# Transformer layers with mixed attention, convolution, gated feed-forward and routed experts

A Trainium2 kernel in raw Bass, and a series of changes to it. Each change is traced through the code, then its result is given.

The kernel keeps activations feature-major in SBUF: each tile is 128 features by 256 tokens, and `xT`, `hT`, `yT` and the arena `ar` hold them. Weights stream by DMA into six ring slots of 4096 columns, and each load waits on the token stored in `freed` for its slot. Instructions are collected in one `Queue` per engine; a token is a semaphore and a count, and `emit` turns the tokens of an item into `wait_ge` calls. PE accumulates into eight PSUM banks, and `read[b]` holds the token of the last reader of bank `b`. The 31-tap convolution lets ACT scale shifted views into the buffers of `cbuf` in rotation while Pool, whose queue is serial, adds them into `cv`.

## The inputs

The reference program's inputs, by name, type and shape:

~~~text
x: float32 [1, 256, 1024]
p: float32 [1, 1, 256, 256]
positions: int32 [1, 256]
w_in: float32 [1, 1024, 1952]
g_pre_mix: float32 [1, 1024]
g_q_lat: float32 [1, 256]
w_q_up: float32 [1, 256, 768]
g_kv_lat: float32 [1, 128]
w_kv_up: float32 [1, 128, 1024]
g_grp_sb: float32 [1, 512]
g_grp_mla: float32 [1, 512]
w_o: float32 [1, 1024, 1024]
g_post_mix: float32 [1, 1024]
g_pre_ffn: float32 [1, 1024]
w_up: float32 [1, 1024, 5632]
conv_w: float32 [1, 3, 5632]
conv_b: float32 [1, 5632]
w_down: float32 [1, 2816, 1024]
g_post_ffn: float32 [1, 1024]
w_ple: float32 [1, 256, 1024]
g_ple_gate: float32 [1, 1024]
w_ple_gate: float32 [1, 1024, 1024]
b_ple_gate: float32 [1, 1024]
g_post_ple: float32 [1, 1024]
c_2: float32 [1, 1024]
mod_w_2: float32 [1, 1024, 6144]
mod_b_2: float32 [1, 6144]
norm1_g_2: float32 [1, 1024]
w_in_2: float32 [1, 1024, 1736]
conv_k_2: float32 [1, 31, 256]
conv_b_2: float32 [1, 256]
conv_ln_g_2: float32 [1, 256]
conv_ln_b_2: float32 [1, 256]
q_norm_g_2: float32 [1, 256]
kv_norm_g_2: float32 [1, 128]
w_uq_2: float32 [1, 256, 8, 64]
w_uk_2: float32 [1, 128, 8, 64]
w_uv_2: float32 [1, 128, 8, 64]
pool_w_2: float32 [1, 4, 64, 64]
pool_scale_2: float32 [1, 256]
w_out_2: float32 [1, 1024, 1024]
norm2_g_2: float32 [1, 1024]
router_g_w_2: float32 [1, 1024, 4]
router_g_b_2: float32 [1, 4]
router_e_w_2: float32 [1, 1024, 4, 8]
router_e_b_2: float32 [1, 4, 8]
exp_w1_2: float32 [1, 32, 1024, 512]
exp_w3_2: float32 [1, 32, 1024, 512]
exp_w2_2: float32 [1, 32, 512, 1024]
final_g_2: float32 [1024]
~~~

## The kernel

This version passes the check below. Parts that the changes do not touch are left out, as marked.

~~~python
import math
import concourse.bass as bass
from concourse import mybir
from contextlib import ExitStack
import numpy as np
F32 = mybir.dt.float32
I32 = mybir.dt.int32
ALU = mybir.AluOpType
ACT = mybir.ActivationFunctionType
AX = mybir.AxisListType
S = 256
NE = 32
RING = 6
SLOT = 4096
EPS = 1e-6
BIG = 1e30
GONE = -3.4e38
OUTSIDE = -3.0e38
COLS = [
    ("g_pre_mix", 8), ("g_q_lat", 2), ("g_kv_lat", 1), ("g_grp", 8), ("g_post_mix", 8), ("g_pre_ffn", 8),
    ("conv_w", 132), ("conv_b", 44), ("g_post_ffn", 8), ("g_ple_gate", 8), ("b_ple_gate", 8), ("g_post_ple", 8),
    ("c", 8), ("mod_b", 48), ("norm1_g", 8), ("conv_k2", 62), ("conv_b2", 2), ("ln_g", 2), ("ln_b", 2),
    ("q_norm", 2), ("kv_norm", 1), ("pool_scale", 2), ("norm2_g", 8), ("final_g", 8), ("router_b", 36),
]
COL = {}
NCOLS = 0
# ... lines 27 to 29 left out
CONSTS = [("ident", 128), ("ntri", 128), ("ones", 128), ("rcount", 512), ("freq", 1), ("sign", 1), ("rev", 16), ("iota", 32)]
CON = {}
NCON = 0
# ... lines 33 to 35 left out
STREAMS = ["win", "wqkv", "wo", "wup", "wdown", "wple", "wgate", "modw", "win2", "wsm2", "wout2", "exps"]
class Queue:
    def __init__(self, sem, serial=False):
        self.sem, self.count, self.items, self.serial = sem, 0, [], serial
    def __call__(self, fn, *waits, inc=1):
        if self.serial and self.count:
            waits += ((self.sem, self.count),)
        self.items.append((waits, fn, self.sem if inc else None, 1))
        self.count += 1 if inc else 0
        return (self.sem, self.count)
    def dma(self, fn, sem, value, *waits):
        self.items.append((waits, fn, sem, 16))
        return (sem, value)
    def emit(self, eng):
        seen = {}
        def wait(w):
            if w is None:
                return
            if isinstance(w, list):
                for x in w:
                    wait(x)
                return
            sem, v = w
            if v > seen.get(id(sem), 0):
                eng.wait_ge(sem, v)
                seen[id(sem)] = v
        for waits, fn, sem, by in self.items:
            for w in waits:
                wait(w)
            if fn is None:
                continue
            ins = fn(eng)
            if sem is not None:
                ins.then_inc(sem, by)
def build(nc, A, out, dbg=None):
    with ExitStack() as ctx:
        def sb(name, shape, dt=F32):
            return ctx.enter_context(nc.sbuf_tensor(name, shape, dt))
        def sem(name):
            return ctx.enter_context(nc.semaphore(name))
        ring = sb("ring", [128, RING * SLOT])
        xT = sb("xT", [128, 2048])
        hT = sb("hT", [128, 2048])
        sq = sb("sq", [128, 2048])
        yT = sb("yT", [128, 2048])
        ar = sb("ar", [128, 17408])
        cols = sb("cols", [128, NCOLS])
        con = sb("con", [128, NCON])
        flag = sb("flag", [128, 1], I32)
        rb = sb("rb", [128, 2, S])
        sd = sb("sd", [128, 2, S])
        misc = sb("misc", [128, 384])
        ps = ctx.enter_context(nc.psum_tensor("ps", [128, 8, 512], F32))
        pe, act, dve = (Queue(sem(f"s_{n}")) for n in ("pe", "act", "dve"))
        pool = Queue(sem("s_pool"), serial=True)
        sp = Queue(None)
        s_ring = [sem(f"s_ring{i}") for i in range(RING)]
        s_out = sem("s_out")
        def load(name, dst, src):
            return sp.dma(lambda e: e.dma_start(dst, src), sem(f"s_{name}"), 16)
        def col(name, k=0, n=1):
            o = COL[name][0] + k
            return cols[:, o:o + n]
        def cn(name):
            o, n = CON[name]
            return con[:, o:o + n]
        def tile(buf, k, o=0):
            return buf[:, o + k * S:o + (k + 1) * S]
        def bank(b, lo=0, hi=512):
            return ps[:, b, lo:hi]
        uses = [0] * RING
        freed = [None] * RING
        turn = [0]
        class Slot:
            def __init__(self, src, n):
                i = turn[0] % RING
                turn[0] += 1
                self.i = i
                uses[i] += 1
                dst = ring[:, i * SLOT:i * SLOT + n]
                self.ready = sp.dma(lambda e: e.dma_start(dst, src), s_ring[i], 16 * uses[i], freed[i])
            def ap(self, lo, n):
                return ring[:, self.i * SLOT + lo:self.i * SLOT + lo + n]
            def free(self, token):
                freed[self.i] = token
        def stream(name, j, n=SLOT):
            return Slot(A[name][j][:, 0:n], n)
        read = [None] * 8
        nextb = [0]
        def take():
            b = nextb[0] % 8
            nextb[0] += 1
            return b
        def mm(o, l, r, start, stop, *waits, inc=0):
            return pe(lambda e: e.matmul(o, l, r, start=start, stop=stop, skip_group_check=True), *waits, inc=inc)
        def chain(o, pairs, *waits, first=True):
            n = len(pairs)
            for k, p in enumerate(pairs):
                t = mm(o, p[0], p[1], first and k == 0, k == n - 1, list(waits) if k == 0 else None,
                       p[2] if len(p) > 2 else None, inc=int(k == n - 1))
            return t
        def a_copy(o, i, *w, scale=1.0):
            return act(lambda e: e.activation(o, i, ACT.Copy, scale=scale), *w)
        def a_fn(o, i, f, *w, **kw):
            return act(lambda e: e.activation(o, i, f, **kw), *w)
        def v_copy(o, i, *w):
            return dve(lambda e: e.tensor_copy(o, i), *w)
        def v_tt(o, a, b, op, *w):
            return dve(lambda e: e.tensor_tensor(o, a, b, op), *w)
        def v_ts(o, a, s1, s2, op0, op1, *w):
            if op1 is None:
                return dve(lambda e: e.tensor_scalar(o, a, s1, None, op0), *w)
            return dve(lambda e: e.tensor_scalar(o, a, s1, s2, op0, op1), *w)
        def v_stt(o, a, s, b, op0, op1, *w):
            return dve(lambda e: e.scalar_tensor_tensor(out=o, in0=a, scalar=s, in1=b, op0=op0, op1=op1), *w)
        def p_tt(o, a, b, op, *w):
            return pool(lambda e: e.tensor_tensor(o, a, b, op), *w)
        def dump(name, ap, *waits):
            if dbg is not None:
                tk = sp.dma(lambda e: e.dma_start(dbg[name], ap), sem("sd_" + name), 16, *waits)
                for q in (pe, act, dve, pool):
                    q.items.append(((tk,), None, None, 0))
        d_x = load("x", xT[:, :], A["xT"])
        d_cols = load("cols", cols[:, :], A["cols"])
        d_con = load("con", con[:, :], A["con"])
        pos_i = sq[:, 1024:1024 + S].bitcast(I32)
        d_pos = load("pos", pos_i, A["pos"])
        ident, ntri, ones = cn("ident"), cn("ntri"), cn("ones")
        eps = misc[:, 0:1]
        t_eps = dve(lambda e: e.memset(misc[:, 0:1], EPS))
        t_half = dve(lambda e: e.memset(misc[:, 1:2], 0.0))
        def norm_scale(src, nt, dim, which, *waits):
            t = a_fn(sq[:, 0:nt * S], src, ACT.Square, *waits)
            b = take()
            t = chain(bank(b, 0, S), [(ones, tile(sq, k)) for k in range(nt)], t, read[b], d_con)
            r = rb[:, which, :]
            t = a_fn(sd[:, which, :], bank(b, 0, S), ACT.Sqrt, t, t_eps, bias=eps, scale=1.0 / dim)
            read[b] = t
            return r, dve(lambda e: e.reciprocal(r, sd[:, which, :]), t)
        def apply_norm(dst, src, gain, nt, r, t_r, *waits, at=0):
            out_t = []
            for k in range(nt):
                out_t.append(v_stt(tile(dst, k, at), tile(src, k), gain(k), r, ALU.mult, ALU.mult, t_r, d_cols, *waits))
            return out_t
        class Norm:
            def __init__(self, which, b):
                self.which, self.b, self.n, self.t = which, b, 0, None
                a_fn(misc[:, 2:3], eps, ACT.Sqrt, t_eps)
            def square(self, i, src, *waits):
                return a_fn(sq[:, i * 512:(i + 1) * 512], src, ACT.Square, self.t if i == 0 else None, *waits)
            def add(self, i, tok):
                for n in range(2):
                    k = 2 * i + n
                    self.t = mm(bank(self.b, 0, S), ones, tile(sq, k), k == 0, k == 7, tok, read[self.b] if k == 0 else None,
                                d_con, inc=int(n == 1))
            def end(self):
                r, d = rb[:, self.which, :], sd[:, self.which, :]
                read[self.b] = t = a_fn(d, bank(self.b, 0, S), ACT.Sqrt, self.t, t_eps, bias=eps, scale=1.0 / 1024)
                return r, dve(lambda e: e.reciprocal(r, d), t)
        def residual(src_banks, gain, r, t_r, nb):
            nx = Norm(1, nb)
            out = []
            for i, b in enumerate(src_banks):
                for n in range(2):
                    t = v_stt(tile(yT, 2 * i + n), bank(b, n * S, n * S + S), gain(2 * i + n), r, ALU.mult, ALU.mult, t_r, d_cols)
                read[b] = t
                o, y = xT[:, i * 512:(i + 1) * 512], yT[:, i * 512:(i + 1) * 512]
                t = p_tt(o, o, y, ALU.add, t)
                out.append(t)
                nx.add(i, nx.square(i, o, t))
            return out, nx.end()
# ... lines 207 to 212 left out
        R = slice(64, 96)
# ... lines 214 to 219 left out
        MAGIC = 12582912.0
# ... lines 221 to 235 left out
        th = apply_norm(hT, xT, lambda k: col("g_pre_mix", k), 8, r, t_r)
        def tiles_of(w, m, nt=8, ncol=512, width=128, src=None, toks=None, at=0):
            src, toks = (hT, th) if src is None else (src, toks)
            return [(w.ap(k * ncol + m, width), tile(src, k, at), toks[k]) for k in range(nt)]
# ... lines 240 to 288 left out
        t_kmr = pool(lambda e: e.tensor_copy(
            ar[R, km:km + 2048].rearrange("p (h t) -> p h t", t=S),
            ar[R, rt:rt + S].rearrange("p (o t) -> p o t", o=1).broadcast_to([32, 8, S])), t_kr)
        def pair(buf, i, n=768):
            return ar[:, buf + (i % 2) * 768:buf + (i % 2) * 768 + n]
        def strict(ap, *w):
            v = ap.rearrange("p (h n) -> p h n", n=384)
            ts = []
            for h in range(2):
                x = v[:, h, :].rearrange("p (c t) -> p c t", t=128)[:, 0:3:2, :]
                ts.append(pool(lambda e, x=x: e.affine_select(out=x, in_=x, pattern=[[0, 2], [1, 128]], base=-1,
                               channel_multiplier=-1, compare_op=ALU.is_ge, fill=0.0), *w))
            return ts
        OB = (6, 7)
        def weighted(i, src, v, t_src, t_vv, obank):
            for par in range(2):
                h = 2 * i + par
                o = ps[64 * par:64 * par + 64, obank, (i % 2) * S:(i % 2) * S + S]
                mm(o, ar[:, v + 64 * h:v + 64 * h + 64], src[:, par * 384:par * 384 + 256], True, False,
                   t_src, t_vv, read[obank] if i % 2 == 0 else None)
                t = mm(o[:, 128:256], ar[:, v + 512 + 64 * h:v + 512 + 64 * h + 64], src[:, par * 384 + 256:par * 384 + 384],
                       False, True, inc=1)
            return t
        def two(b):
            return ps[:, b:b + 2, 0:384]
        def as2(ap):
            return ap.rearrange("p (h n) -> p h n", n=384)
        z_done, c_done, w_done, pv_done, exp_done = {}, {}, {}, {}, {}
# ... lines 317 to 352 left out
        def mod_slot(j):
# ... lines 354 to 365 left out
            t_mod.append(t)
            read[mb] = t = v_tt(mod[:, 4 * j:4 * j + 4], ps[:, mb, 0:4], col("mod_b", 4 * j, 4), ALU.add, t, d_cols)
            t_mod.append(t)
        nones = misc[:, 128:256]
        t_no = dve(lambda e: e.memset(misc[:, 128:256], -1.0))
        t_sps = {}
        for i in range(6):
# ... lines 373 to 376 left out
                sb_weights(i - 1, [t_sps[i - 1], t_no, d_con])
            mod_slot(2 * i + 1)
            if i >= 2:
                j = i - 2
                pv_done[j] = weighted(j, pair(wT, j), vS, w_done[j], t_v, OB[j // 2])
        t_osb = []
        for j in range(2):
            read[OB[j]] = a_copy(oT[:, 512 * j:512 * j + 512], bank(OB[j]), pv_done[2 * j + 1])
            t_osb.append(read[OB[j]])
        dump("o_sb", oT[:, 0:1024], t_osb)
        nextb[0] = 0
        r, t_r = norm_scale(lat[:, 0:512], 2, 256, 0, t1, t_osb)
        t_qn = apply_norm(ar, lat, lambda k: col("g_q_lat", k), 2, r, t_r, at=qn)
        r, t_r = norm_scale(lat[:, 512:768], 1, 128, 1, tk)
        t_kvn = v_stt(ar[:, kvn:kvn + S], lat[:, 512:768], col("g_kv_lat"), r, ALU.mult, ALU.mult, t_r)
        w = stream("wqkv", 0, 3072)
        SWP, KVU = 768, 2048
        t_qm, t_km = [], []
        for i in range(4):
            b, b2 = take(), take()
            for par in range(2):
                h = 2 * i + par
                chain(ps[0:96, b, par * S:par * S + S],
                      [(w.ap(k * 1024 + 96 * h, 96), tile(ar, k, qn), t_qn[k]) for k in range(2)], w.ready, read[b])
                t = chain(ps[R, b2, par * S:par * S + S],
                          [(w.ap(k * 1024 + SWP + 32 * h, 32), tile(ar, k, qn)) for k in range(2)], read[b2])
            q2 = ar[:, qm + 512 * i:qm + 512 * i + 512]
            tq1 = a_copy(q2[0:64, :], ps[0:64, b, :], t)
            x1 = q2[R, :].rearrange("p (h t) -> p h t", t=S)
            o = rt + 2 * S
            x2 = ar[R, o:o + 512].rearrange("p (h t) -> p h t", t=S)
# ... lines 408 to 427 left out
        w.free(t)
        def softmax_heads(score_pair, mask_pair, scale, v, t_vv, bufs, small):
            sbuf, pbuf = bufs
            turned, done = {}, {}
            ptok = {}
            def part1(i):
                b = 2 * (i % 2)
                t = score_pair(i, b)
                s = pair(sbuf, i)
                t = mask_pair(i, b, s, t, turned.get(i - 2))
                m = small[:, (i % 2) * 16:(i % 2) * 16 + 16]
                s2 = as2(s)
                t1 = dve(lambda e: e.tensor_reduce(m[:, 0:2], s2[:, :, 0:128], AX.X, ALU.max), t, ptok.get(i - 2))
                t2 = dve(lambda e: e.tensor_reduce(m[:, 2:4], s2[:, :, 128:384], AX.X, ALU.max), t)
                t3 = v_ts(m[:, 4:8], m[:, 0:4], -scale, None, ALU.mult, None, t1, t2)
                te = []
                for par in range(2):
                    for lo, hi, c in ((0, 128, par), (128, 384, 2 + par)):
                        x = s[:, par * 384 + lo:par * 384 + hi]
                        te.append(a_fn(x, x, ACT.Exp, t3, bias=m[:, 4 + c:5 + c], scale=scale,
                                       accum_out=m[:, 8 + c:9 + c]))
                t4 = dve(lambda e: e.reciprocal(m[:, 12:16], m[:, 8:12]), te)
                tn = []
                for par in range(2):
                    for lo, hi, c in ((0, 128, par), (128, 384, 2 + par)):
                        x = s[:, par * 384 + lo:par * 384 + hi]
                        tn.append(v_ts(x, x, m[:, 12 + c:13 + c], None, ALU.mult, None, t4))
                ptok[i] = tn
            def part2(i):
                b = 4
                s = pair(sbuf, i)
                for par in range(2):
                    for n, lo in ((0, 0), (1, 128), (2, 256)):
                        x = s[:, par * 384 + lo:par * 384 + lo + 128]
                        o = ps[:, b + par, n * 128:n * 128 + 128]
                        t = pe(lambda e, x=x, o=o: e.transpose(o, x, ident), ptok[i], read[b], read[b + 1],
                               inc=int(par == 1 and n == 2))
                turned[i] = t
                p = pair(pbuf, i)
                read[b] = read[b + 1] = a_copy(as2(p), two(b), t, done.get(i - 2))
                return read[b]
            for i in range(6):
                if i < 4:
                    part1(i)
                if 1 <= i < 5:
                    turned[10 + i - 1] = part2(i - 1)
                if i >= 2:
                    j = i - 2
                    done[j] = weighted(j, pair(pbuf, j), v, turned[10 + j], t_vv, OB[j // 2])
            return done
        def mla_scores(i, b):
            for par in range(2):
                h = 2 * i + par
                q, k = qm + S * h, km + S * h
                mm(ps[:, b + par, 0:128], ar[0:96, q:q + 128], ar[0:96, k:k + 128], True, True,
                   t_qm, t_km, t_kmr, read[b], read[b + 1])
                t = mm(ps[:, b + par, 128:384], ar[0:96, q + 128:q + 256], ar[0:96, k:k + 256], True, True, inc=1)
            return t
        def mla_mask(i, b, s, t, t_free):
            t = a_copy(as2(s), two(b), t, t_free)
            read[b] = read[b + 1] = t
            ts = []
            for par in range(2):
                x = s[:, par * 384:par * 384 + 384].rearrange("p (c t) -> p c t", t=128)[:, 0:3:2, :]
                ts.append(pool(lambda e, x=x: e.affine_select(out=x, in_=x, pattern=[[0, 2], [-1, 128]], base=0,
                               channel_multiplier=1, compare_op=ALU.is_ge, fill=OUTSIDE), t))
            return ts
        small = misc[:, 16:48]
        done = softmax_heads(mla_scores, mla_mask, 96 ** -0.5, vm, t_vm, (sA, wT), small)
        t_om = []
        for j in range(2):
            read[OB[j]] = a_copy(oT[:, 1024 + 512 * j:1024 + 512 * j + 512], bank(OB[j]), done[2 * j + 1])
            t_om.append(read[OB[j]])
        dump("o_mla", oT[:, 1024:2048], t_om)
        nextb[0] = 0
        r, t_r = norm_scale(oT[:, 0:1024], 4, 512, 0, t_osb)
        tg = apply_norm(hT, hT, lambda k: col("g_grp", k), 4, r, t_r)
        r, t_r = norm_scale(oT[:, 1024:2048], 4, 512, 1, t_om)
        for k in range(4, 8):
            tg.append(v_stt(tile(hT, k), tile(hT, k), col("g_grp", k), r, ALU.mult, ALU.mult, t_r))
        def project(name, src, toks, norm=None):
            banks, ts, sqd = [], [], None
            for j in range(2):
                w = stream(name, j)
                for i in range(2):
                    b = take()
                    chain(bank(b, 0, S), tiles_of(w, 256 * i, src=src, toks=toks), w.ready, read[b])
                    t = chain(bank(b, S, 512), tiles_of(w, 256 * i + 128, src=src, toks=toks))
                    banks.append(b)
                    ts.append(t)
                    if norm is not None:
                        if sqd is not None:
                            norm.add(2 * j + i - 1, sqd)
                        sqd = norm.square(2 * j + i, bank(b), t)
                w.free(t)
            if norm is not None:
                norm.add(3, sqd)
            return banks, ts
        nm = Norm(0, 7)
        banks, ts = project("wo", hT, tg, nm)
        r, t_r = nm.end()
        t_x, (r, t_r) = residual(banks, lambda k: col("g_post_mix", k), r, t_r, 6)
        dump("x1", xT[:, :], t_x)
        th = apply_norm(hT, xT, lambda k: col("g_pre_ffn", k), 8, r, t_r)
        fT, gv = 0, 5632
        t_f = []
        FB = (0, 1, 4, 5)
        conv_prev = [None, None]
        for j in range(11):
            w = stream("wup", j)
            bufs = []
            for half in range(2):
                b = FB[(2 * j + half) % 4]
                chain(bank(b, 0, S), tiles_of(w, 256 * half), w.ready, read[b])
                t = chain(bank(b, S, 512), tiles_of(w, 256 * half + 128))
                o = gv + 1024 * (j % 2) + 512 * half
                yu = []
                for i in range(2):
                    f = 2 * j + i + 22 * half
                    y, u = ar[:, o + S * i:o + S * i + S], ps[:, b, S * i:S * i + S]
                    t1 = a_fn(y, u, ACT.Identity, t, conv_prev[j % 2], d_cols, scale=col("conv_w", 88 + f),
                              bias=col("conv_b", f))
                    yu.append((f, y, u))
                t2 = [t1, t1]
                for d in (1, 2):
                    for i, (f, y, u) in enumerate(yu):
                        t2[i] = v_stt(y[:, d:S], u[:, 0:S - d], col("conv_w", 44 * (2 - d) + f), y[:, d:S],
                                      ALU.mult, ALU.add, t2[i])
                t1 = t2
                read[b] = t1
                bufs.append((ar[:, o:o + 512], t1))
            w.free(t)
            (g, tg_), (v, tv_) = bufs
            t1 = a_fn(g, g, ACT.Gelu_apprx_tanh, tg_)
            t1 = v_tt(ar[:, fT + 512 * j:fT + 512 * j + 512], g, v, ALU.mult, t1, tv_)
            conv_prev[j % 2] = t1
            t_f += [t1, t1]
        DB = (4, 5, 6, 7)
        nm, sqd = Norm(0, 0), []
        for j in range(6):
            nk = 4 if j < 5 else 2
            w = stream("wdown", j, nk * 1024)
            for k in range(nk):
                for m in range(8):
                    f = 4 * j + k
                    t = mm(ps[:, DB[m // 2], (m % 2) * S:(m % 2) * S + S], w.ap(k * 1024 + 128 * m, 128), tile(ar, f, fT),
                           f == 0 and m % 2 == 0, f == 21, w.ready, t_f[f], read[DB[m // 2]],
                           inc=int((k == nk - 1 and m == 7) or (f == 21 and m % 2 == 1)))
                    if f == 21 and m % 2 == 1:
                        sqd.append(nm.square(m // 2, bank(DB[m // 2]), t))
            w.free(t)
        for i in range(4):
            nm.add(i, sqd[i])
        r, t_r = nm.end()
        t_x, (r, t_r) = residual(DB, lambda k: col("g_post_ffn", k), r, t_r, 1)
        dump("x2", xT[:, :], t_x)
        th = apply_norm(hT, xT, lambda k: col("g_ple_gate", k), 8, r, t_r)
        pT, eT = 0, 512
        d_p = sp.dma(lambda e: e.dma_start(ar[:, pT:pT + 512], A["pT"]), sem("s_p"), 16, t)
        w = stream("wple", 0, 2048)
        nextb[0] = 0
        t_e = []
        for i in range(4):
            b = take()
            for n in range(2):
                t = chain(bank(b, n * S, n * S + S), [(w.ap(k * 1024 + 256 * i + 128 * n, 128), tile(ar, k, pT)) for k in range(2)],
                          w.ready, d_p, read[b])
            read[b] = a_copy(ar[:, eT + 512 * i:eT + 512 * i + 512], bank(b), t)
            t_e.append(read[b])
        w.free(t)
        nm = Norm(0, 5)
        banks, ts, sqd, tts = [], [], None, []
        for j in range(2):
            w = stream("wgate", j)
            for i in range(2):
# ... lines 603 to 608 left out
                read[b] = t1
                y = yT[:, 512 * c:512 * c + 512]
                t1 = v_tt(y, y, ar[:, eT + 512 * c:eT + 512 * c + 512], ALU.mult, t1, t_e[c])
                tts.append(t1)
                if sqd is not None:
                    nm.add(c - 1, sqd)
                sqd = nm.square(c, y, t1)
            w.free(t)
        nm.add(3, sqd)
        r, t_r = nm.end()
        nx, t_x = Norm(1, 6), []
        for i in range(4):
            for n in range(2):
                k = 2 * i + n
                t = v_stt(tile(yT, k), tile(yT, k), col("g_post_ple", k), r, ALU.mult, ALU.mult, t_r, tts)
            o, y = xT[:, i * 512:(i + 1) * 512], yT[:, i * 512:(i + 1) * 512]
            t = p_tt(o, o, y, ALU.add, t)
            t_x.append(t)
            nx.add(i, nx.square(i, o, t))
        r_x = nx.end()
        dump("x3", xT[:, :], t_x)
        def modulated(part_scale, part_shift, gain, r_x):
            gc = misc[:, 320:328]
            t_g = v_stt(gc, mod[:, 8 * part_scale:8 * part_scale + 8], 1.0, col(gain, 0, 8), ALU.add, ALU.mult, t_mod)
            r, t_r = r_x
            th = apply_norm(hT, xT, lambda k: gc[:, k:k + 1], 8, r, t_r, t_g)
            o = []
            for k in range(8):
                o.append(v_ts(tile(hT, k), tile(hT, k), mod[:, 8 * part_shift + k:8 * part_shift + k + 1], None, ALU.add, None, th[k]))
            return o
        up, cacc, ctmp = 0, 576, 1088
# ... lines 640 to 643 left out
        sA, wT = 13888, 15424
        t_z = pool(lambda e: e.memset(ar[:, up:up + 576], 0.0), t_x)
        t_z2 = pool(lambda e: e.memset(ar[:, kiz:kiz + 512], 0.0), t_x)
        t_z3 = pool(lambda e: e.memset(ar[:, pu:pu + 2176], 0.0), t_x)
        th = modulated(1, 0, "norm1_g", r_x)
        w = stream("win2", 0)
        bv, bg = take(), take()
# ... lines 651 to 662 left out
        for c in range(2):
            t_ca = a_fn(ar[:, cacc + S * c:cacc + S * c + S], upad[:, c, 0:S], ACT.Identity, t_u, d_cols,
                        scale=col("conv_k2", 31 * c), bias=col("conv_b2", c))
        def taps(lo, hi):
            t = t_ca
            for k in range(lo, hi):
                o = ar[:, cbuf[k % 6]:cbuf[k % 6] + 512]
                for c in range(2):
                    t = a_fn(o[:, S * c:S * c + S], upad[:, c, k:k + S], ACT.Copy, t_cp.get(k - 6), scale=col("conv_k2", 31 * c + k))
                t_cp[k] = p_tt(cv, cv, o, ALU.add, t)
            return t_cp[hi - 1]
        taps(1, 9)
        w = stream("win2", 1)
        t_qi = []
        for j in range(2):
            b = take()
            chain(bank(b, 0, S), tiles_of(w, 256 * j), w.ready, read[b])
            t = chain(bank(b, S, 512), tiles_of(w, 256 * j + 128))
            read[b] = a_copy(ar[:, qi + 512 * j:qi + 512 * j + 512], bank(b), t)
            t_qi.append(read[b])
        w.free(t)
        taps(9, 17)
        w = stream("win2", 2)
        bq, bk = take(), take()
        chain(bank(bq, 0, S), tiles_of(w, 0), w.ready, read[bq])
        t1 = chain(bank(bq, S, 512), tiles_of(w, 128))
        chain(bank(bk, 0, S), tiles_of(w, 256), read[bk])
        t = chain(bank(bk, S, 512), tiles_of(w, 384))
        w.free(t)
        read[bq] = t1 = a_copy(yT[:, 0:512], bank(bq), t1)
        tk = a_copy(yT[:, 512:768], bank(bk, 0, S), t)
        a_copy(ar[0:64, kiz:kiz + S], ps[0:64, bk, S:512], t, t_z2)
        read[bk] = t_ki = a_copy(ar[64:128, kiz + S:kiz + 512], ps[64:128, bk, S:512], t, t_z2)
        taps(17, 25)
        w = stream("win2", 3, 8 * 264)
        b = take()
        chain(bank(b, 0, S), tiles_of(w, 0, ncol=264), w.ready, read[b])
        t = chain(bank(b, S, 512), tiles_of(w, 128, ncol=264))
        puv = ar[:, pu:pu + 544].rearrange("p (c t) -> p c t", t=272)
        read[b] = t_pu = a_copy(puv[:, :, 16:272], bank(b).rearrange("p (c t) -> p c t", t=S), t, t_z3)
        b = take()
        for j in range(2):
            t = chain(ps[:, b, 8 * j:8 * j + 8],
                      [(hT[:, k * S + 128 * j:k * S + 128 * j + 128], w.ap(k * 264 + 256, 8), th[k]) for k in range(8)], read[b])
        w.free(t)
        wi = misc[:, 336:352]
        read[b] = t_wi = a_copy(wi, ps[:, b, 0:16], t)
        tcv = taps(25, 31)
        def pview(o, c):
            return ar[:, o:o + 272 * c].rearrange("p (c t) -> p c t", t=272)
        t2 = p_tt(pview(p2, 2)[:, :, 16:272], puv[:, :, 16:272], puv[:, :, 15:271], ALU.add, t_pu)
        t4 = p_tt(pview(p4, 2)[:, :, 16:272], pview(p2, 2)[:, :, 16:272], pview(p2, 2)[:, :, 14:270], ALU.add, t2)
        q4 = pview(p4, 2)[:, 1:2, :]
        t8 = p_tt(pview(p8, 1)[:, :, 16:272], q4[:, :, 16:272], q4[:, :, 12:268], ALU.add, t4)
        q8 = pview(p8, 1)
        t16 = p_tt(pview(p16, 1)[:, :, 16:272], q8[:, :, 16:272], q8[:, :, 8:264], ALU.add, t8)
# ... lines 719 to 773 left out
        UQ, UK, UV, RW = 0, 1024, 2048, 2560
# ... lines 775 to 802 left out
        def dsa_scores(i, b):
            for par in range(2):
                q = qabs + S * (2 * i + par)
                mm(ps[:, b + par, 0:128], ar[:, q:q + 128], ar[:, ckvn:ckvn + 128], True, True,
                   t_qa, t_ckv, read[b], read[b + 1])
                t = mm(ps[:, b + par, 128:384], ar[:, q + 128:q + 256], ar[:, ckvn:ckvn + 256], True, True, inc=1)
            return t
        def dsa_mask(i, b, s, t, t_free):
            m2 = ma.rearrange("p (o n) -> p o n", o=1).broadcast_to([128, 2, 384])
            t = v_tt(as2(s), two(b), m2, ALU.add, t, t_free, t_ma, tcv)
            read[b] = read[b + 1] = t
            return t
        t_mix = []
        def conv_norm():
            b = 6
            t = chain(bank(b, 0, S), [(ones, tile(ar, k, cacc)) for k in range(2)], tcv, read[b])
            read[b] = t = a_copy(rb[:, 0, :], bank(b, 0, S), t, t_cq, scale=1.0 / 256)
            tds = [v_tt(tile(ar, c, cacc), tile(ar, c, cacc), rb[:, 0, :], ALU.subtract, t) for c in range(2)]
            r, t_r = norm_scale(ar[:, cacc:cacc + 512], 2, 256, 1, tds, t_ckv)
            tds = [v_tt(tile(ar, c, cacc), tile(ar, c, cacc), r, ALU.mult, t_r) for c in range(2)]
            for c in range(2):
                t_mix.append(a_fn(tile(yT, c), tile(ar, c, cacc), ACT.Silu, tds[c], t_cq, t_ckv,
                                  scale=col("ln_g", c), bias=col("ln_b", c)))
            dump("y_conv", yT[:, 0:512], t_mix)
        done = softmax_heads(dsa_scores, dsa_mask, 0.125, vd, t_vd, (sA, wT), small)
        t_at = []
        for j in range(2):
            read[OB[j]] = a_copy(yT[:, 512 + 512 * j:1024 + 512 * j], bank(OB[j]), done[2 * j + 1])
            t_at.append(read[OB[j]])
        dump("y_att", yT[:, 512:1536], t_at)
        b = take()
        for c in range(2):
            t = chain(bank(b, S * c, S * c + S), [(pw[:, 128 * c:128 * c + 128], tile(ar, c, pmx), t_pm)], t_rw, read[b])
        for c in range(2):
            t_p = a_fn(tile(yT, 6 + c), bank(b, S * c, S * c + S), ACT.Copy, t, scale=col("pool_scale", c))
        read[b] = t_p
        dump("y_pool", yT[:, 1536:2048], t_p)
        conv_norm()
        nextb[0] = 0
        toks = [t_mix[0], t_mix[1], t_at[0], t_at[0], t_at[1], t_at[1], t_p, t_p]
        banks, ts = project("wout2", yT, toks)
        nx, tt = Norm(1, take()), []
        for i, b in enumerate(banks):
            for n in range(2):
                k = 2 * i + n
                tt.append(v_stt(tile(xT, k), bank(b, n * S, n * S + S), mod[:, 16 + k:17 + k], tile(xT, k), ALU.mult, ALU.add, ts[i], t_mod))
            read[b] = tt[-1]
            nx.add(i, nx.square(i, xT[:, i * 512:(i + 1) * 512], tt))
        r_x = nx.end()
        t_x = tt
        dump("x4", xT[:, :], t_x)
        th = modulated(4, 3, "norm2_g", r_x)
        b = take()
        for j in range(2):
            t = chain(ps[:, b, 36 * j:36 * j + 36],
                      [(hT[:, k * S + 128 * j:k * S + 128 * j + 128], rw[:, 36 * k:36 * k + 36], th[k]) for k in range(8)], read[b], t_rw)
        go = 0
        lg = ar[:, go:go + 72].rearrange("p (j n) -> p j n", n=36)
        rbias = col("router_b", 0, 36).rearrange("p (o n) -> p o n", o=1).broadcast_to([128, 2, 36])
        read[b] = t = v_tt(lg, ps[:, b, 0:72].rearrange("p (j n) -> p j n", n=36), rbias, ALU.add, t, done[3], tt)
        def alloc(n):
            nonlocal go
            o = ar[:, go:go + 2 * n].rearrange("p (j n) -> p j n", n=n)
            go += 2 * n
            return o
        go = 80
        def rmax(x, t):
            m = alloc(1)
            return m, dve(lambda e: e.tensor_reduce(m[:, :, 0], x, AX.X, ALU.max), t)
        def bc(m, n):
            return m.broadcast_to([128, 2, n])
        def softmax_small(x, n, t):
            m, t = rmax(x, t)
            d = alloc(n)
            t = v_tt(d, x, bc(m, n), ALU.subtract, t)
            t = a_fn(d, d, ACT.Exp, t)
            s_ = alloc(1)
            t1 = dve(lambda e: e.tensor_reduce(s_[:, :, 0], d, AX.X, ALU.add), t)
            t1 = dve(lambda e: e.reciprocal(s_, s_), t1)
            return d, v_tt(d, d, bc(s_, n), ALU.mult, t1)
        def first_max(p, n, t):
            m, t = rmax(p, t)
            k = alloc(n)
            t1 = v_tt(k, p, bc(m, n), ALU.is_equal, t)
            rv = cn("rev")[:, 0:n].rearrange("p (o n) -> p o n", o=1).broadcast_to([128, 2, n])
            t1 = v_tt(k, k, rv, ALU.mult, t1)
            m2, t1 = rmax(k, t1)
            return m, k, v_tt(k, k, bc(m2, n), ALU.is_equal, t1)
# ... lines 891 to 919 left out
        G = alloc(32)
        M = alloc(32)
# ... lines 922 to 968 left out
        YB = (4, 5, 6, 7)
# ... lines 970 to 1035 left out
        def add_experts(t):
            tt = []
            for i, b in enumerate(YB):
                for n in range(2):
                    k = 2 * i + n
                    tt.append(v_stt(tile(xT, k), bank(b, n * S, n * S + S), mod[:, 40 + k:41 + k], tile(xT, k),
                                    ALU.mult, ALU.add, t, t_mod))
                read[b] = tt[-1]
            return tt
# ... lines 1045 to 1047 left out
        o_ring = [sem(f"o_ring{i}") for i in range(RING)]
        def overflow(pe, act, dve, sp):
            uses, freed, turn = [0] * RING, [None] * RING, [0]
            def slot(j):
                i = turn[0] % RING
                turn[0] += 1
                uses[i] += 1
                dst = ring[:, i * SLOT:(i + 1) * SLOT]
                return i, sp.dma(lambda e: e.dma_start(dst, A["exps"][j]), o_ring[i], 16 * uses[i], freed[i])
            def omm(o, l, r, start, stop, *waits, inc=0):
                return pe(lambda e: e.matmul(o, l, r, start=start, stop=stop, skip_group_check=True), *waits, inc=inc)
            rd = [None] * 8
            gT, grow, gbc, oa, sl = 1024, 1536, 2048, 2560, 4608
# ... lines 1061 to 1067 left out
            for ex in range(NE):
# ... lines 1069 to 1101 left out
                for k in range(4):
                    i, rdy = slot(12 * (ex // 4) + 8 + k)
                    for m in range(8):
                        o = i * SLOT + 1024 * q + 128 * m
                        a_ = ar[:, oa + 1024 * p + S * k:oa + 1024 * p + S * k + S]
                        t = omm(ps[:, YB[m // 2], (m % 2) * S:(m % 2) * S + S], ring[:, o:o + 128], a_,
                                ex == 0 and k == 0 and m % 2 == 0, ex == NE - 1 and k == 3, rdy, acts[k], inc=int(m == 7))
                    freed[i] = t
                t_a2[p] = t
            for m in range(8):
                o, y, g2 = tile(xT, m), ps[:, YB[m // 2], (m % 2) * S:(m % 2) * S + S], mod[:, 40 + m:41 + m]
                t = dve(lambda e, o=o, y=y, g2=g2: e.scalar_tensor_tensor(out=o, in0=y, scalar=g2, in1=o, op0=ALU.mult,
                                                                          op1=ALU.add), t)
            return t
        ends = [(q.sem, q.count) for q in (pe, act, dve, pool)]
        o_sp = Queue(None)
        t_end = overflow(*others, o_sp)
        o_pe, o_act, o_dve = others
        def branch(mine, over):
            def run(e):
                if mine is not sp:
                    pass
                e.wait_ge(*t_flag)
                reg = e.alloc_register()
                e.reg_load(reg, flag[0:1, 0:1])
                with e.If_ne(reg, 0):
                    for s_, n in ends:
                        e.wait_ge(s_, n)
                    over.emit(e)
                    e.wait_ge(*t_end)
            mine.items.append(((), run, None, 0))
        for mine, over in ((pe, o_pe), (act, o_act), (dve, o_dve), (sp, o_sp)):
            branch(mine, over)
        nextb[0] = 0
        r, t_r = norm_scale(xT[:, :], 8, 1024, 0, tt)
        tt = apply_norm(yT, xT, lambda k: col("final_g", k), 8, r, t_r)
        sp.dma(lambda e: e.dma_start(out, yT[:, :]), s_out, 16, tt)
        total = 16
        block = ctx.enter_context(nc.Block())
        @block.sync
        def _(e):
            sp.emit(e)
            e.wait_ge(s_out, total)
        @block.tensor
        def _(e):
            pe.emit(e)
        @block.vector
        def _(e):
            dve.emit(e)
        @block.scalar
        def _(e):
            act.emit(e)
        @block.gpsimd
        def _(e):
            pool.emit(e)
def _feat(a):
    t, k = a.shape
    return np.ascontiguousarray(a.T.reshape(k // 128, 128, t).transpose(1, 0, 2).reshape(128, -1))
def _rows(w):
    k, n = w.shape
    return w.reshape(k // 128, 128, n).transpose(1, 0, 2)
def _slots(parts):
    out = np.zeros((len(parts), 128, SLOT), np.float32)
    for i, w in enumerate(parts):
        x = _rows(w).reshape(128, -1)
        out[i, :, :x.shape[1]] = x
    return out
def lay_out(I):
    L = {k: np.asarray(v) for k, v in I.items()}
# ... lines 1171 to 1173 left out
    A = {}
# ... lines 1175 to 1177 left out
    def c128(v):
        return v.reshape(-1, 128).T
# ... lines 1180 to 1249 left out
def kernel(**inputs):
# ... lines 1251 to 1254 left out
    for name, a in lay_out(inputs).items():
        a = np.ascontiguousarray(a)
        arrays[f"in_{name}"] = a
        aps[name] = nc.dram_tensor(f"in_{name}", a.shape, mybir.dt.from_np(a.dtype), kind="ExternalInput").ap()
    out = nc.dram_tensor("out_0", (128, 2048), F32, kind="ExternalOutput").ap()
# ... lines 1260 to 1264 left out
~~~

## The check

Each version is built for the chip and then run in the instruction-level simulator with its race detector on. The run must end, and the outputs must be finite and agree with the reference within bounds. A version can fail by a data race (a PSUM bank conflict among them), a semaphore race, a deadlock, NaN or inf, wrong values, a read of memory that it has not written, or a refusal by the build. The simulator fills memory that was never written with NaN and refuses most reads of bytes that still belong to an earlier tile.

## Change 1, to the kernel above

~~~diff
--- before.py
+++ after.py
@@ -4,6 +4,7 @@
 from contextlib import ExitStack
 import numpy as np
 F32 = mybir.dt.float32
+F32R = mybir.dt.float32r
 I32 = mybir.dt.int32
 ALU = mybir.AluOpType
 ACT = mybir.ActivationFunctionType
@@ -75,9 +76,13 @@
             return ctx.enter_context(nc.semaphore(name))
         ring = sb("ring", [128, RING * SLOT])
         xT = sb("xT", [128, 2048])
+        with nc.sbuf_tensor("fr_h", [128, 2048], F32R) as fr_h:
+            pass
         hT = sb("hT", [128, 2048])
         sq = sb("sq", [128, 2048])
         yT = sb("yT", [128, 2048])
+        with nc.sbuf_tensor("fr", [128, 17408], F32R) as fr:
+            pass
         ar = sb("ar", [128, 17408])
         cols = sb("cols", [128, NCOLS])
         con = sb("con", [128, NCON])
@@ -529,50 +534,87 @@
         t_x, (r, t_r) = residual(banks, lambda k: col("g_post_mix", k), r, t_r, 6)
         dump("x1", xT[:, :], t_x)
         th = apply_norm(hT, xT, lambda k: col("g_pre_ffn", k), 8, r, t_r)
-        fT, gv = 0, 5632
+        XH, XL, FH, FL, WP = 0, 2048, 4096, 9728, 15360
+        def split(src, hi, lo, low, *waits):
+            t = a_copy(hi, src, *waits)
+            return low(lo, src, hi.bitcast(F32), ALU.subtract, t)
+        wp_n, wp_free = [0], [None] * 4
+        def weight_parts(src, low, *waits):
+            i = wp_n[0] % 4
+            wp_n[0] += 1
+            buf, o = (fr, WP + 1024 * i) if i < 2 else (fr_h, 1024 * (i - 2))
+            h, l = buf[:, o:o + 512], buf[:, o + 512:o + 1024]
+            return i, h, l, split(src, h, l, low, wp_free[i], tx if i >= 2 else None, *waits)
+        tx = []
+        for k in range(8):
+            tx.append(split(tile(hT, k), tile(fr, k, XH), tile(fr, k, XL), v_tt, th[k], tg))
         t_f = []
         FB = (0, 1, 4, 5)
         conv_prev = [None, None]
+        def activate(j, bs, t):
+            bufs = []
+            for half in range(2):
+                b, o, yu = bs[half], 1024 * (j % 2) + 512 * half, []
+                for i in range(2):
+                    f = 2 * j + i + 22 * half
+                    y, u = yT[:, o + S * i:o + S * i + S], ps[:, b, S * i:S * i + S]
+                    t1 = a_fn(y, u, ACT.Identity, t, conv_prev[j % 2], d_cols, scale=col("conv_w", 88 + f),
+                              bias=col("conv_b", f))
+                    yu.append((f, y, u, t1))
+                t2 = [x[3] for x in yu]
+                yield
+                for d in (1, 2):
+                    for i, (f, y, u, _) in enumerate(yu):
+                        t2[i] = v_stt(y[:, d:S], u[:, 0:S - d], col("conv_w", 44 * (2 - d) + f), y[:, d:S],
+                                      ALU.mult, ALU.add, t2[i])
+                    if d == 1:
+                        yield
+                read[b] = t2
+                bufs.append((yT[:, o:o + 512], t2))
+            (g, tg_), (v, tv_) = bufs
+            t1 = a_fn(g, g, ACT.Gelu_apprx_tanh, tg_)
+            yield
+            t1 = p_tt(g, g, v, ALU.mult, t1, tv_)
+            yield
+            t1 = split(g, fr[:, FH + 512 * j:FH + 512 * j + 512], fr[:, FL + 512 * j:FL + 512 * j + 512], p_tt, t1)
+            conv_prev[j % 2] = t1
+            t_f.extend([t1, t1])
+        behind = None
         for j in range(11):
             w = stream("wup", j)
-            bufs = []
-            for half in range(2):
-                b = FB[(2 * j + half) % 4]
-                chain(bank(b, 0, S), tiles_of(w, 256 * half), w.ready, read[b])
-                t = chain(bank(b, S, 512), tiles_of(w, 256 * half + 128))
-                o = gv + 1024 * (j % 2) + 512 * half
-                yu = []
-                for i in range(2):
-                    f = 2 * j + i + 22 * half
-                    y, u = ar[:, o + S * i:o + S * i + S], ps[:, b, S * i:S * i + S]
-                    t1 = a_fn(y, u, ACT.Identity, t, conv_prev[j % 2], d_cols, scale=col("conv_w", 88 + f),
-                              bias=col("conv_b", f))
-                    yu.append((f, y, u))
-                t2 = [t1, t1]
-                for d in (1, 2):
-                    for i, (f, y, u) in enumerate(yu):
-                        t2[i] = v_stt(y[:, d:S], u[:, 0:S - d], col("conv_w", 44 * (2 - d) + f), y[:, d:S],
-                                      ALU.mult, ALU.add, t2[i])
-                t1 = t2
-                read[b] = t1
-                bufs.append((ar[:, o:o + 512], t1))
+            bs = [FB[(2 * j + half) % 4] for half in range(2)]
+            for k in range(8):
+                i, wh, wl, t_w = weight_parts(w.ap(512 * k, 512), p_tt if k % 4 == 3 else v_tt, w.ready)
+                for m in range(4):
+                    o, c = bank(bs[m // 2], (m % 2) * S, (m % 2) * S + S), slice(128 * m, 128 * m + 128)
+                    xh, xl = tile(fr, k, XH), tile(fr, k, XL)
+                    mm(o, wh[:, c], xh, k == 0 and m % 2 == 0, False, t_w, tx[k], read[bs[m // 2]])
+                    mm(o, wh[:, c], xl, False, False)
+                    t = mm(o, wl[:, c], xh, False, k == 7, inc=int(m == 3))
+                wp_free[i] = t
+                if behind is not None and k >= 1:
+                    next(behind, None)
             w.free(t)
-            (g, tg_), (v, tv_) = bufs
-            t1 = a_fn(g, g, ACT.Gelu_apprx_tanh, tg_)
-            t1 = v_tt(ar[:, fT + 512 * j:fT + 512 * j + 512], g, v, ALU.mult, t1, tv_)
-            conv_prev[j % 2] = t1
-            t_f += [t1, t1]
+            behind = activate(j, bs, t)
+        for _ in behind:
+            pass
         DB = (4, 5, 6, 7)
         nm, sqd = Norm(0, 0), []
         for j in range(6):
             nk = 4 if j < 5 else 2
             w = stream("wdown", j, nk * 1024)
             for k in range(nk):
+                f = 4 * j + k
+                fh, fl = tile(fr, f, FH), tile(fr, f, FL)
                 for m in range(8):
-                    f = 4 * j + k
-                    t = mm(ps[:, DB[m // 2], (m % 2) * S:(m % 2) * S + S], w.ap(k * 1024 + 128 * m, 128), tile(ar, f, fT),
-                           f == 0 and m % 2 == 0, f == 21, w.ready, t_f[f], read[DB[m // 2]],
-                           inc=int((k == nk - 1 and m == 7) or (f == 21 and m % 2 == 1)))
+                    if m % 4 == 0:
+                        i, wh, wl, t_w = weight_parts(w.ap(k * 1024 + 128 * m, 512), p_tt if k == 3 and m else v_tt, w.ready)
+                    o, c = ps[:, DB[m // 2], (m % 2) * S:(m % 2) * S + S], slice(128 * (m % 4), 128 * (m % 4) + 128)
+                    mm(o, wh[:, c], fh, f == 0 and m % 2 == 0, False, t_w, t_f[f], read[DB[m // 2]])
+                    mm(o, wh[:, c], fl, False, False)
+                    t = mm(o, wl[:, c], fh, False, f == 21, inc=int(m % 4 == 3 or (f == 21 and m % 2 == 1)))
+                    if m % 4 == 3:
+                        wp_free[i] = t
                     if f == 21 and m % 2 == 1:
                         sqd.append(nm.square(m // 2, bank(DB[m // 2]), t))
             w.free(t)
~~~

The change runs the `wup` and `wdown` matmuls on float32r high and low parts held in `fr` and `fr_h`, and interleaves each conv and gating step, now in `yT`, with the next slot's matmuls. Two things are to be checked: whether every write through `fr` or `fr_h` is ordered after the last use of the `ar` or `hT` bytes beneath it, and whether `activate` sets `read`, `conv_prev` and `t_f` before they are used.

The first writes through `fr` are the `tx` copies, which wait on `th[k]` and `tg`, behind `residual` and the whole `wo` projection. Weight copies follow them on ACT, a strict FIFO, and those into `fr_h` also wait on all of `tx`, the last reads of `hT`. `activate` yields six times and `k >= 1` gives seven `next` calls a slot, so `read`, `conv_prev` and `t_f` are set within one slot. Both places hold.

Inside `activate`, the two `ACT.Identity` calls of a half read columns 0:256 and 256:512 of one bank. `t2 = [x[3] for x in yu]` makes the first `v_stt` wait on the first call only. For slots 0 to 9 a weight `v_tt`, queued in between, waits on a later ACT copy.

`for _ in behind:` drains slot 10 with nothing in between. On bank `FB[20 % 4]`, bank 0, DVE's read is unordered against ACT's second read, which the Trainium skill's PSUM page makes a collision. Half 1 repeats it later, on bank 1.

Verdict: it fails with a data race.

Result: the version failed with a data race.

~~~text
PsumBankConflict: PSUM bank conflict (core 0): DVE READ(ps) and the earlier Activation READ(ps) both use PSUM bank 0, partitions 0-31, and nothing orders them: the earlier instruction is Activation instruction #239 and engine DVE is only synchronized with Activation instructions through #238. Two engines may not access one 2048-byte PSUM bank within the same 32-partition quadrant at the same time, reads included and whether or not their bytes overlap (here partitions 0-127 on Activation and 0-127 on DVE): the bank is one single-ported RAM per partition and the hardware does not arbitrate. On trn2 the NEFF runs to completion and NRT reports TRAINIUM_NC_ERROR_TYPE_PSUM_COLLISION (NRT_EXEC_COMPLETED_WITH_ERR, code 1004), a colliding read can return corrupted data and a colliding Activation or DVE write is mostly dropped; measured for every pairing of a PE write, an Activation read or write and a DVE read or write in one block, clean across quadrants and across banks. Order the two with a semaphore wait, or put them on different banks. (neuron-cc's scheduler fences such pairs, in a pass concourse does not run; Tile serializes the accesses to each PSUM bank.)
[cut]
~~~

## Change 2, to the kernel above

~~~diff
--- before.py
+++ after.py
@@ -62,12 +62,10 @@
         for waits, fn, sem, by in self.items:
             for w in waits:
                 wait(w)
-            if fn is None:
-                continue
             ins = fn(eng)
             if sem is not None:
                 ins.then_inc(sem, by)
-def build(nc, A, out, dbg=None):
+def build(nc, A, out):
     with ExitStack() as ctx:
         def sb(name, shape, dt=F32):
             return ctx.enter_context(nc.sbuf_tensor(name, shape, dt))
@@ -150,11 +148,6 @@
             return dve(lambda e: e.scalar_tensor_tensor(out=o, in0=a, scalar=s, in1=b, op0=op0, op1=op1), *w)
         def p_tt(o, a, b, op, *w):
             return pool(lambda e: e.tensor_tensor(o, a, b, op), *w)
-        def dump(name, ap, *waits):
-            if dbg is not None:
-                tk = sp.dma(lambda e: e.dma_start(dbg[name], ap), sem("sd_" + name), 16, *waits)
-                for q in (pe, act, dve, pool):
-                    q.items.append(((tk,), None, None, 0))
         d_x = load("x", xT[:, :], A["xT"])
         d_cols = load("cols", cols[:, :], A["cols"])
         d_con = load("con", con[:, :], A["con"])
@@ -383,7 +376,6 @@
         for j in range(2):
             read[OB[j]] = a_copy(oT[:, 512 * j:512 * j + 512], bank(OB[j]), pv_done[2 * j + 1])
             t_osb.append(read[OB[j]])
-        dump("o_sb", oT[:, 0:1024], t_osb)
         nextb[0] = 0
         r, t_r = norm_scale(lat[:, 0:512], 2, 256, 0, t1, t_osb)
         t_qn = apply_norm(ar, lat, lambda k: col("g_q_lat", k), 2, r, t_r, at=qn)
@@ -498,7 +490,6 @@
         for j in range(2):
             read[OB[j]] = a_copy(oT[:, 1024 + 512 * j:1024 + 512 * j + 512], bank(OB[j]), done[2 * j + 1])
             t_om.append(read[OB[j]])
-        dump("o_mla", oT[:, 1024:2048], t_om)
         nextb[0] = 0
         r, t_r = norm_scale(oT[:, 0:1024], 4, 512, 0, t_osb)
         tg = apply_norm(hT, hT, lambda k: col("g_grp", k), 4, r, t_r)
@@ -527,7 +518,6 @@
         banks, ts = project("wo", hT, tg, nm)
         r, t_r = nm.end()
         t_x, (r, t_r) = residual(banks, lambda k: col("g_post_mix", k), r, t_r, 6)
-        dump("x1", xT[:, :], t_x)
         th = apply_norm(hT, xT, lambda k: col("g_pre_ffn", k), 8, r, t_r)
         fT, gv = 0, 5632
         t_f = []
@@ -580,7 +570,6 @@
             nm.add(i, sqd[i])
         r, t_r = nm.end()
         t_x, (r, t_r) = residual(DB, lambda k: col("g_post_ffn", k), r, t_r, 1)
-        dump("x2", xT[:, :], t_x)
         th = apply_norm(hT, xT, lambda k: col("g_ple_gate", k), 8, r, t_r)
         pT, eT = 0, 512
         d_p = sp.dma(lambda e: e.dma_start(ar[:, pT:pT + 512], A["pT"]), sem("s_p"), 16, t)
@@ -626,7 +615,6 @@
             t_x.append(t)
             nx.add(i, nx.square(i, o, t))
         r_x = nx.end()
-        dump("x3", xT[:, :], t_x)
         def modulated(part_scale, part_shift, gain, r_x):
             gc = misc[:, 320:328]
             t_g = v_stt(gc, mod[:, 8 * part_scale:8 * part_scale + 8], 1.0, col(gain, 0, 8), ALU.add, ALU.mult, t_mod)
@@ -693,7 +681,6 @@
         tk = a_copy(yT[:, 512:768], bank(bk, 0, S), t)
         a_copy(ar[0:64, kiz:kiz + S], ps[0:64, bk, S:512], t, t_z2)
         read[bk] = t_ki = a_copy(ar[64:128, kiz + S:kiz + 512], ps[64:128, bk, S:512], t, t_z2)
-        taps(17, 25)
         w = stream("win2", 3, 8 * 264)
         b = take()
         chain(bank(b, 0, S), tiles_of(w, 0, ncol=264), w.ready, read[b])
@@ -823,20 +810,17 @@
             for c in range(2):
                 t_mix.append(a_fn(tile(yT, c), tile(ar, c, cacc), ACT.Silu, tds[c], t_cq, t_ckv,
                                   scale=col("ln_g", c), bias=col("ln_b", c)))
-            dump("y_conv", yT[:, 0:512], t_mix)
         done = softmax_heads(dsa_scores, dsa_mask, 0.125, vd, t_vd, (sA, wT), small)
         t_at = []
         for j in range(2):
             read[OB[j]] = a_copy(yT[:, 512 + 512 * j:1024 + 512 * j], bank(OB[j]), done[2 * j + 1])
             t_at.append(read[OB[j]])
-        dump("y_att", yT[:, 512:1536], t_at)
         b = take()
         for c in range(2):
             t = chain(bank(b, S * c, S * c + S), [(pw[:, 128 * c:128 * c + 128], tile(ar, c, pmx), t_pm)], t_rw, read[b])
         for c in range(2):
             t_p = a_fn(tile(yT, 6 + c), bank(b, S * c, S * c + S), ACT.Copy, t, scale=col("pool_scale", c))
         read[b] = t_p
-        dump("y_pool", yT[:, 1536:2048], t_p)
         conv_norm()
         nextb[0] = 0
         toks = [t_mix[0], t_mix[1], t_at[0], t_at[0], t_at[1], t_at[1], t_p, t_p]
@@ -850,7 +834,6 @@
             nx.add(i, nx.square(i, xT[:, i * 512:(i + 1) * 512], tt))
         r_x = nx.end()
         t_x = tt
-        dump("x4", xT[:, :], t_x)
         th = modulated(4, 3, "norm2_g", r_x)
         b = take()
         for j in range(2):
@@ -1119,8 +1102,6 @@
         o_pe, o_act, o_dve = others
         def branch(mine, over):
             def run(e):
-                if mine is not sp:
-                    pass
                 e.wait_ge(*t_flag)
                 reg = e.alloc_register()
                 e.reg_load(reg, flag[0:1, 0:1])
~~~

The change removes `dump`, the `dbg` parameter, the `fn is None` skip in `emit` and an empty `if` in `branch`, and deletes the call `taps(17, 25)`. Two things are to be checked: whether every item still queued gives `emit` a callable `fn`, and whether the remaining `taps` calls add every `conv_k2` tap into `cv` and order each `cbuf` reuse through `t_cp`.

The printed lines that append to `items` are in `__call__`, `dma`, `branch` and `dump`. The first three store a callable, and only `dump` stored `None`. With `dump` gone, `ins = fn(eng)` has a function to call, and the first place holds.

In `taps`, ACT writes product k into `cbuf[k % 6]` and Pool adds it into `cv`. The write waits on `t_cp.get(k - 6)`, the add that last read that buffer. The remaining calls cover k = 1 to 8, 9 to 16 and 25 to 30. At k = 25 the buffer is `cbuf[1]`, last read by the add of k = 13, but `t_cp.get(19)` returns `None`, which `wait` passes over. ACT's latest Pool wait is that of k = 16, on `t_cp[10]`; adds 11, 12 and 13 come after it. ACT's write therefore races with Pool's read.

`cv` also lacks 8 of its 31 taps. That shows only when outputs are compared, and the racing write comes first.

Verdict: it fails with a data race.

Result: the version failed with a data race.

~~~text
RaceCondition: Single-core race (core 0)
WRITE(ar) without proper synchronization with prior op READ(ar) which is Pool instruction #60, but this WRITE is only synchronized with Pool instructions through #57.
Prior Instruction I-10477 :  PL TensorTensor wait:S[s_pool]>=54 out=[dt.float32@ar_set+576:[[17408, 128], [1, 512]]] in=[dt.float32@ar_set+576:[[17408, 128], [1, 512]], dt.float32@ar_set+14400:[[17408, 128], [1, 512]]] op=AluOpType.add  update:S[s_pool]++1
Current Instruction I-9814 : ACT Activation out=[dt.float32@ar_set+14400:[[17408, 128], [1, 256]]] in=[dt.float32@ar_set+25:[[17408, 128], [1, 256]], 0, dt.float32@cols_set+332:[[432, 128], [1, 1]], 0] func=ActivationFunctionType.Copy  update:S[s_act]++1
~~~

## Change 3, to the kernel above

This one passes the check and is taken as given; later changes start from it.

~~~diff
--- before.py
+++ after.py
@@ -4,6 +4,7 @@
 from contextlib import ExitStack
 import numpy as np
 F32 = mybir.dt.float32
+F32R = mybir.dt.float32r
 I32 = mybir.dt.int32
 ALU = mybir.AluOpType
 ACT = mybir.ActivationFunctionType
@@ -62,12 +63,10 @@
         for waits, fn, sem, by in self.items:
             for w in waits:
                 wait(w)
-            if fn is None:
-                continue
             ins = fn(eng)
             if sem is not None:
                 ins.then_inc(sem, by)
-def build(nc, A, out, dbg=None):
+def build(nc, A, out):
     with ExitStack() as ctx:
         def sb(name, shape, dt=F32):
             return ctx.enter_context(nc.sbuf_tensor(name, shape, dt))
@@ -150,11 +149,6 @@
             return dve(lambda e: e.scalar_tensor_tensor(out=o, in0=a, scalar=s, in1=b, op0=op0, op1=op1), *w)
         def p_tt(o, a, b, op, *w):
             return pool(lambda e: e.tensor_tensor(o, a, b, op), *w)
-        def dump(name, ap, *waits):
-            if dbg is not None:
-                tk = sp.dma(lambda e: e.dma_start(dbg[name], ap), sem("sd_" + name), 16, *waits)
-                for q in (pe, act, dve, pool):
-                    q.items.append(((tk,), None, None, 0))
         d_x = load("x", xT[:, :], A["xT"])
         d_cols = load("cols", cols[:, :], A["cols"])
         d_con = load("con", con[:, :], A["con"])
@@ -383,7 +377,6 @@
         for j in range(2):
             read[OB[j]] = a_copy(oT[:, 512 * j:512 * j + 512], bank(OB[j]), pv_done[2 * j + 1])
             t_osb.append(read[OB[j]])
-        dump("o_sb", oT[:, 0:1024], t_osb)
         nextb[0] = 0
         r, t_r = norm_scale(lat[:, 0:512], 2, 256, 0, t1, t_osb)
         t_qn = apply_norm(ar, lat, lambda k: col("g_q_lat", k), 2, r, t_r, at=qn)
@@ -498,7 +491,6 @@
         for j in range(2):
             read[OB[j]] = a_copy(oT[:, 1024 + 512 * j:1024 + 512 * j + 512], bank(OB[j]), done[2 * j + 1])
             t_om.append(read[OB[j]])
-        dump("o_mla", oT[:, 1024:2048], t_om)
         nextb[0] = 0
         r, t_r = norm_scale(oT[:, 0:1024], 4, 512, 0, t_osb)
         tg = apply_norm(hT, hT, lambda k: col("g_grp", k), 4, r, t_r)
@@ -527,7 +519,6 @@
         banks, ts = project("wo", hT, tg, nm)
         r, t_r = nm.end()
         t_x, (r, t_r) = residual(banks, lambda k: col("g_post_mix", k), r, t_r, 6)
-        dump("x1", xT[:, :], t_x)
         th = apply_norm(hT, xT, lambda k: col("g_pre_ffn", k), 8, r, t_r)
         fT, gv = 0, 5632
         t_f = []
@@ -580,7 +571,6 @@
             nm.add(i, sqd[i])
         r, t_r = nm.end()
         t_x, (r, t_r) = residual(DB, lambda k: col("g_post_ffn", k), r, t_r, 1)
-        dump("x2", xT[:, :], t_x)
         th = apply_norm(hT, xT, lambda k: col("g_ple_gate", k), 8, r, t_r)
         pT, eT = 0, 512
         d_p = sp.dma(lambda e: e.dma_start(ar[:, pT:pT + 512], A["pT"]), sem("s_p"), 16, t)
@@ -626,7 +616,6 @@
             t_x.append(t)
             nx.add(i, nx.square(i, o, t))
         r_x = nx.end()
-        dump("x3", xT[:, :], t_x)
         def modulated(part_scale, part_shift, gain, r_x):
             gc = misc[:, 320:328]
             t_g = v_stt(gc, mod[:, 8 * part_scale:8 * part_scale + 8], 1.0, col(gain, 0, 8), ALU.add, ALU.mult, t_mod)
@@ -823,20 +812,17 @@
             for c in range(2):
                 t_mix.append(a_fn(tile(yT, c), tile(ar, c, cacc), ACT.Silu, tds[c], t_cq, t_ckv,
                                   scale=col("ln_g", c), bias=col("ln_b", c)))
-            dump("y_conv", yT[:, 0:512], t_mix)
         done = softmax_heads(dsa_scores, dsa_mask, 0.125, vd, t_vd, (sA, wT), small)
         t_at = []
         for j in range(2):
             read[OB[j]] = a_copy(yT[:, 512 + 512 * j:1024 + 512 * j], bank(OB[j]), done[2 * j + 1])
             t_at.append(read[OB[j]])
-        dump("y_att", yT[:, 512:1536], t_at)
         b = take()
         for c in range(2):
             t = chain(bank(b, S * c, S * c + S), [(pw[:, 128 * c:128 * c + 128], tile(ar, c, pmx), t_pm)], t_rw, read[b])
         for c in range(2):
             t_p = a_fn(tile(yT, 6 + c), bank(b, S * c, S * c + S), ACT.Copy, t, scale=col("pool_scale", c))
         read[b] = t_p
-        dump("y_pool", yT[:, 1536:2048], t_p)
         conv_norm()
         nextb[0] = 0
         toks = [t_mix[0], t_mix[1], t_at[0], t_at[0], t_at[1], t_at[1], t_p, t_p]
@@ -850,7 +836,6 @@
             nx.add(i, nx.square(i, xT[:, i * 512:(i + 1) * 512], tt))
         r_x = nx.end()
         t_x = tt
-        dump("x4", xT[:, :], t_x)
         th = modulated(4, 3, "norm2_g", r_x)
         b = take()
         for j in range(2):
@@ -1119,8 +1104,6 @@
         o_pe, o_act, o_dve = others
         def branch(mine, over):
             def run(e):
-                if mine is not sp:
-                    pass
                 e.wait_ge(*t_flag)
                 reg = e.alloc_register()
                 e.reg_load(reg, flag[0:1, 0:1])
~~~

## Change 4, on top of change 3

~~~diff
--- before.py
+++ after.py
@@ -4,7 +4,6 @@
 from contextlib import ExitStack
 import numpy as np
 F32 = mybir.dt.float32
-F32R = mybir.dt.float32r
 I32 = mybir.dt.int32
 ALU = mybir.AluOpType
 ACT = mybir.ActivationFunctionType
@@ -670,7 +669,6 @@
             read[b] = a_copy(ar[:, qi + 512 * j:qi + 512 * j + 512], bank(b), t)
             t_qi.append(read[b])
         w.free(t)
-        taps(9, 17)
         w = stream("win2", 2)
         bq, bk = take(), take()
         chain(bank(bq, 0, S), tiles_of(w, 0), w.ready, read[bq])
~~~

The change removes the name `F32R` and deletes the call `taps(9, 17)` between the second and third `win2` slots. Two things are to be checked: whether the remaining `taps` calls add every `conv_k2` tap that the reference needs into `cv`, and whether `t_cp.get(k - 6)` gives each `cbuf` rewrite a wait on the `p_tt` that last read that buffer.

`conv_k2` has 62 columns, 31 taps for each of two feature tiles. `t_ca` takes tap 0, and the remaining calls are `taps(1, 9)`, `taps(17, 25)` and `taps(25, 31)`, which take 8, 8 and 6 more. That makes 23 taps, so 9 to 16 never reach `cv` and its values are wrong. This fault shows only when the outputs are compared, after the whole kernel has run.

The second place is met earlier. Product k goes into `cbuf[k % 6]`, and k = 17 selects `cbuf[5]`. Its last reader is Pool's add of k = 5. The ACT write asks for `t_cp.get(11)`, a key that only the deleted call stored, so it gets `None` and `wait` returns without a `wait_ge`.

ACT's newest wait on Pool is the one of k = 8, on `t_cp[2]`; the `t_z2` wait in between names an older memset. Adds 3, 4 and 5 lie beyond that count. Pool can still be reading `cbuf[5]` when ACT overwrites it, which is a data race.

Verdict: it fails with a data race.

Result: the version failed with a data race.

~~~text
RaceCondition: Single-core race (core 0)
WRITE(ar) without proper synchronization with prior op READ(ar) which is Pool instruction #52, but this WRITE is only synchronized with Pool instructions through #49.
Prior Instruction I-10453 :  PL TensorTensor wait:S[s_pool]>=46 out=[dt.float32@ar_set+576:[[17408, 128], [1, 512]]] in=[dt.float32@ar_set+576:[[17408, 128], [1, 512]], dt.float32@ar_set+16448:[[17408, 128], [1, 512]]] op=AluOpType.add  update:S[s_pool]++1
Current Instruction I-9786 : ACT Activation out=[dt.float32@ar_set+16448:[[17408, 128], [1, 256]]] in=[dt.float32@ar_set+17:[[17408, 128], [1, 256]], 0, dt.float32@cols_set+324:[[432, 128], [1, 1]], 0] func=ActivationFunctionType.Copy  update:S[s_act]++1
~~~
